# A change to a kernel

A Trainium2 kernel in raw Bass. Each change is traced through the code before it is run; then its result is given, and at the end why.

## The inputs

From the reference program:

~~~python
D_MODEL = 1024
BATCH = 1
SEQ = 256
DEPTH = 2
CTX_LEN = 256
GRID_W = 64
N_EVEN = (DEPTH + 1) // 2
N_ODD = DEPTH // 2
EPS = 1e-6
CONV_W = 3
SSD_HEADS = 8
SSD_HEAD_DIM = 64
SSD_INNER = SSD_HEADS * SSD_HEAD_DIM
SSD_GROUPS = 2
SSD_STATE = 64
SSD_CHUNK = 128
SSD_CONV_DIM = SSD_INNER + 2 * SSD_GROUPS * SSD_STATE
ATT_Q_HEADS = 8
ATT_KV_HEADS = 2
ATT_HEAD_DIM = 64
ATT_BLOCK = 128
WINDOW = 128
ROPE_THETA = 10000.0
ML_HEADS = 8
ML_QK_DIM = 64
ML_V_DIM = 128
ML_CHUNK = 128
ML_INNER = ML_HEADS * ML_V_DIM
ML_QKV = 2 * ML_HEADS * ML_QK_DIM + ML_INNER
N_EXPERTS = 16
N_GROUPS = 4
TOPK_GROUP = 1
TOP_K = 2
D_EXPERT = 512
EVEN_SIZES = (SSD_INNER, SSD_CONV_DIM, 2 * SSD_HEADS, ATT_Q_HEADS * ATT_HEAD_DIM, ATT_KV_HEADS * ATT_HEAD_DIM, ATT_KV_HEADS * ATT_HEAD_DIM)
EVEN_IN = sum(EVEN_SIZES)
EVEN_MIX = SSD_INNER + ATT_Q_HEADS * ATT_HEAD_DIM
ODD_SIZES = (ML_QKV, ML_INNER, 2 * ML_HEADS, 2 * ML_HEADS)
ODD_IN = sum(ODD_SIZES)
~~~

The reference program's inputs, by name, type and shape:

~~~text
x: float32 [1, 256, 1024]
c: float32 [1, 1024]
ctx: float32 [1, 256, 1024]
c_ctx: float32 [1024]
router_w: float32 [1024, 16]
router_b: float32 [16]
norm_mix: float32 [2, 1024]
norm_ffn: float32 [2, 1024]
w_mod: float32 [2, 1024, 6144]
b_mod: float32 [2, 6144]
ev_w_in: float32 [1, 1024, 2064]
ev_conv_w: float32 [1, 3, 768]
ev_conv_b: float32 [1, 768]
ev_dt_bias: float32 [1, 2, 8]
ev_a_log: float32 [1, 2, 8]
ev_d_skip: float32 [1, 8]
ev_ssd_norm: float32 [1, 512]
ev_q_norm: float32 [1, 64]
ev_k_norm: float32 [1, 64]
ev_sink: float32 [1, 8]
ev_w_out: float32 [1, 1024, 1024]
od_w_in: float32 [1, 1024, 3104]
od_conv_w: float32 [1, 3, 2048]
od_conv_b: float32 [1, 2048]
od_igate_b: float32 [1, 2, 8]
od_fgate_b: float32 [1, 2, 8]
od_head_norm: float32 [1, 1024]
od_w_out: float32 [1, 1024, 1024]
moe_w1: float32 [2, 16, 1024, 512]
moe_w3: float32 [2, 16, 1024, 512]
moe_w2: float32 [2, 16, 512, 1024]
~~~

## The kernel

This version passes the check below. Parts that the changes do not touch are left out, as marked.

~~~python
import concourse.bass as bass
from concourse import mybir
from concourse.alu_op_type import AluOpType as ALU
import numpy as np
F32 = mybir.dt.float32
BF16 = mybir.dt.bfloat16
U32 = mybir.dt.uint32
ACT = mybir.ActivationFunctionType
AX = mybir.AxisListType
P = 128
D = 1024
KD = D // P
NT = 4
TOK = NT * P
STREAM = 256
H = 8
DIR1 = 32
ROWS = DIR1 + H
PARTS = 2 * DIR1 + H
# ... lines 20 to 24 left out
QKV = 768
OD_CONV = 2048
OD_GATES = 3072
DV = 128
VA = DV + 1
# ... lines 30 to 34 left out
NSLOT = 4
# ... lines 36 to 40 left out
def tile_of(step, d):
    return step if d == 0 else (1, 0, 3, 2)[step]
def hybrid_program(nc, x, c, ctx, c_ctx, router_w, router_b, norm_mix, norm_ffn, w_mod, b_mod,
# ... lines 44 to 48 left out
    def S(name):
        if name not in sems:
            sems[name] = nc.alloc_semaphore(name)
        return sems[name]
    def counter():
        seen = {}
        def more(name, k=1):
# ... lines 56 to 62 left out
    cf = sb("cf", [P, const_f.shape[1]])
# ... lines 64 to 68 left out
    modrow = sb("modrow", [P, 512])
    mcol = sb("mcol", [P, 2, 48, 2])
# ... lines 71 to 76 left out
    hnorm = sb("hnorm", [P, D])
# ... lines 78 to 92 left out
    ident = cf[:, 0:P]
    eiota = cf[:, 128:144]
    edesc = cf[:, 144:160]
    tokid = cf[:, 160:164]
    ones = cf[:, 164:164 + P]
    cosb = cf[:, 292:292 + 128].rearrange("p (t n) -> p t n", t=2)
# ... lines 99 to 105 stand in the diff
    upper = cb[:, 2 * P:3 * P]
    decmask = [cb[:, 384 + 512 * d:384 + 512 * (d + 1)] for d in range(2)]
    iotab = cb[:, 2432:2432 + P]
    headsel = cb[0:PARTS, 2560 + 6 * NT:2560 + 6 * NT + H]
# ... lines 110 to 114 left out
    def view(at, shape, dt=F32):
        n = int(np.prod(shape))
        assert at + n <= AREA, (at + n, AREA)
        v = arena[:, at:at + n]
        names = "abcd"[:len(shape)]
        if len(shape) == 1:
            return v
        return v.rearrange(f"p ({' '.join(names)}) -> p {' '.join(names)}", **dict(zip(names, shape)))
# ... lines 123 to 125 left out
    xbcT = view(8192, [6, TOK])
# ... lines 127 to 129 left out
    btok = view(18432, [NT, P])
    cbT = view(18944, [2, NT, P])
    sq = view(19968, [4, TOK])
    tq = view(22016, [4, TOK])
    cq = view(24064, [NT, 4, ROWS])
    catT = hT
    grow_out = [view(7168, [D]), view(6144, [D])]
    grow_comb = [view(17408, [D]), view(18432, [D])]
# ... lines 138 to 146 stand in the diff
    eb = view(21504 + 160, [4, ROWS])
    qT = view(4096, [4, TOK])
    kT2 = view(6144, [2, TOK])
    kdup = view(7168, [NT, 4, 64])
# ... lines 151 to 158 left out
    psum = nc.alloc_psum_tensor("psum", [P, 8, 512], F32)
    def bank(b, n=512):
        return psum[:, b, 0:n]
# ... lines 162 to 168 left out
    FIRST = 4
# ... lines 170 to 202 left out
    pe_more, act_more, dve_more, pool_more, sp_more = (counter() for _ in range(5))
    pe, act, dve, pool, sp = nc.tensor, nc.scalar, nc.vector, nc.gpsimd, nc.sync
    def dve_step(ins):
        ins.then_inc(S("dve_step"), 1)
        dve.wait_ge(*dve_more("dve_step"))
    def act_step(ins):
        ins.then_inc(S("act_step"), 1)
        act.wait_ge(*act_more("act_step"))
    def pool_step(ins):
        ins.then_inc(S("pool_step"), 1)
# ... lines 213 to 249 left out
    def act_setup():
        act.wait_ge(*act_more("cols_ready"))
        act.activation(stat2[:, 0, 0:16], colsa[:, 32:48], ACT.Exp, scale=-1.0).then_inc(S("c_exp"), 1)
    def act_setup_rest():
        act.wait_ge(S("params"), PARAMS_IN)
        act.activation(rowpar[:, 4:5], rowpar[:, 1:2], ACT.Exp).then_inc(S("c_exp"), 1)
    def pe_setup():
        pe.wait_ge(S("first_params"), 16 * len(FIRST_PARAMS))
        pe.transpose(psum[:, 0, 0:16], rc[0:16, :], ident[0:16, 0:16]).then_inc(S("cols_full"), 1)
# ... lines 259 to 279 left out
    def dve_setup_rest():
# ... lines 281 to 287 left out
        dve_step(dve.tensor_scalar(rowpar[:, 4:5], rowpar[:, 4:5], -1.0, None, ALU.mult))
        dve_step(dve.tensor_scalar(qkw[:, 1:8, :], qkw[:, 0:1, :].broadcast_to([P, 7, 64]), 1.0, None, ALU.mult))
        dve_step(dve.tensor_scalar(qkw[:, 9, :], qkw[:, 8, :], 1.0, None, ALU.mult))
# ... lines 291 to 298 stand in the diff
            j = 32 * (k % 4)
            mm = pe.matmul(psum[j:j + 32, 7, :], spad[:, k, :], w[:, k, :], start=k < 4, stop=k >= 4)
# ... lines 301 to 308 stand in the diff
        pe_mod_cols(m)
    def act_mod(m):
        act.wait_ge(*act_more("mod_full"))
        if m > 0:
            act.wait_ge(*act_more("modcol_full"))
        act.activation(modrow[:], bank(7), ACT.Copy).then_inc(S("modrow_ready"), 1)
# ... lines 315 to 322 stand in the diff
        v2 = bcol[:, :, MODC * l + a:MODC * l + b]
        for s_ in range(2):
            dve.tensor_tensor(v[:, :, :, s_], v[:, :, :, s_], v2, ALU.add).then_inc(S("mod_done"), 1)
# ... lines 326 to 373 left out
    def act_evac_ht(l, which, tiles, k):
        act.wait_ge(*act_more("ht_full", 1 if k == 0 else 2))
        for dst, src, a, b in ht_halves(l, which, tiles, k):
            last = act.activation(dst, src, ACT.Identity, bias=b, scale=a)
        last.then_inc(S("ht_act"), 1)
# ... lines 379 to 387 left out
    def dve_norm_rows(l, which, tiles):
        dve.wait_ge(S("acol_ready"), ACOL_AFTER[l, which])
        for k in range(1, KD, 2):
            dve.wait_ge(*dve_more("ht_full", 2))
            for dst, src, a, b in ht_halves(l, which, tiles, k):
                last = dve.tensor_scalar(dst, src, a, b, ALU.mult, ALU.add)
            last.then_inc(S("ht_dve"), 1)
# ... lines 395 to 416 left out
    def pe_in_even():
        done, at = [], None
        for i, (kind, b, who) in enumerate(IN_EVEN):
# ... lines 420 to 422 left out
            bk = i % 6
            pos = EV0 + {"xbc": b // 4, "dt": 1, "kv": 2, "q": 3, "z": 4}[kind]
            if pos != at:
                weights_here(pos)
                at = pos
# ... lines 428 to 442 left out
    def act_in_even(*kinds):
        for i, (kind, b, who) in enumerate(IN_EVEN):
# ... lines 445 to 448 left out
            if kind == "xbc":
                ins = act.activation(raw[:, b, :, 1:STREAM + 1], src.rearrange("p (s n) -> p s n", s=2), ACT.Copy)
            elif kind == "kv":
                ins = act.activation(qkv[:, b, 512:QKV], src[:, 0:256], ACT.Copy)
            elif kind == "q":
                ins = act.activation(qkv[:, b, 0:512], src, ACT.Copy)
            else:
                ins = act.activation(zs[:, b, :], src, ACT.Silu)
            ins.then_inc(S("in_act"), 1)
    def act_conv():
        for b in range(6):
            act.wait_ge(*act_more("conv_ready"))
            act.activation(xbcT[:, b, :], xbcT[:, b, :], ACT.Silu).then_inc(S("conv_done"), 1)
    def dve_conv(dst, src, wcol, bcol):
        dst = dst.rearrange("p (s n) -> p s n", s=src.shape[1])
# ... lines 464 to 467 left out
    def dve_in_even():
# ... lines 469 to 481 left out
        for d in range(2):
            a = slice(DIR1 * d, DIR1 * d + H)
            last = dve.tensor_tensor(sq[a, 0, :], sq[a, 0, :], gtmp[a, :], ALU.add)
            dve_step(last) if d == 0 else last.then_inc(S("in_dve"), 1)
    qn = view(16384, [10, 64])
    def dve_qk_norm():
# ... lines 488 to 494 left out
        for t in range(NT):
            qk = qk_of(t)
# ... lines 497 to 522 left out
    def act_log1p_exp(e):
        act.wait_ge(*act_more("row_dve"))
        act.activation(e, e, ACT.Exp, scale=-1.0).then_inc(S("row_act"), 1)
# ... lines 526 to 530 left out
    def dve_true_order(dst, src, nq):
        dve_step(dve.tensor_copy(dst[0:DIR1, 0:nq, :], src[0:DIR1, 0:nq, :]))
        for q in range(nq):
            last = dve.tensor_copy(dst[DIR1:ROWS, q, :].rearrange("p (s n) -> p s n", s=2),
                                   src[DIR1:ROWS, q, :].rearrange("p (s n) -> p s n", s=2)[:, :, ::-1])
            dve_step(last) if q < nq - 1 else last.then_inc(S("tq_ready"), 1)
# ... lines 537 to 541 left out
    def pool_split(i, a, b, rest, parts):
        pool.wait_ge(S("dg_ready"), 2 * i + 1)
        for d in range(2):
            pool_step(pool.memset(parts[d][0:PARTS], 0.0))
        for d in range(2):
# ... lines 547 to 549 left out
            last = pool.tensor_tensor(parts[d][2 * DIR1:PARTS], rest[src], b[src], ALU.subtract)
            last.then_inc(S("pool_step" if d == 0 else "dg_ready"), 1)
            if d == 0:
                pool.wait_ge(*pool_more("pool_step"))
        pool.wait_ge(S("dg_ready"), 2 * i + 2)
# ... lines 555 to 560 left out
    def dve_ssd_rows():
# ... lines 562 to 568 left out
        for st in range(4):
# ... lines 570 to 576 left out
        dve.tensor_tensor(dg[0:ROWS, :, :], ETOT.unsqueeze(2).broadcast_to([ROWS, 4, ROWS]),
                          ident[0:ROWS, 0:ROWS].unsqueeze(1).broadcast_to([ROWS, 4, ROWS]), ALU.mult
                          ).then_inc(S("dg_ready"), 1)
    def act_ssd_rows():
# ... lines 581 to 585 left out
        for st in range(4):
            act.activation(d_[:, P * st:P * st + P], x0[:, P * st:P * st + P], ACT.Exp, scale=-1.0, bias=TOT[:, st:st + 1])
        act.activation(ETOT, TOT, ACT.Exp).then_inc(S("row_act"), 1)
    def pe_ssd_prepare():
# ... lines 590 to 597 left out
        for g in range(2):
            if g:
                pe.wait_ge(*pe_more("xs_ready", 1))
# ... lines 601 to 604 left out
        pe.wait_ge(*pe_more("xs_ready", 3))
# ... lines 606 to 612 left out
        pe.wait_ge(S("dg_ready"), 1)
        pe.matmul(bank(3, 4 * ROWS), ones[0:ROWS, :], dg[0:ROWS, :, :].rearrange("p s r -> p (s r)"), start=True, stop=True
                  ).then_inc(S("pre_full"), 1)
    def act_ssd_prepare():
        act.wait_ge(S("qk_normed"), 1)
        for t in range(NT):
            act.wait_ge(*act_more("pre_full"))
            act.activation(xs[:, t, :], bank(t), ACT.Copy).then_inc(S("xs_ready"), 1)
# ... lines 621 to 628 stand in the diff
        dve_step(dve.tensor_copy(cbT[:, 0].rearrange("p t n -> p (t n)"), bank(5)))
        dve.wait_ge(*dve_more("pre_full", 1))
# ... lines 631 to 646 stand in the diff
    def colq(t, q, d):
        return cq[:, t, q, DIR1 * d:DIR1 * d + H].unsqueeze(2).broadcast_to([P, H, 64])
    def heads(v):
        return v.rearrange("p (h n) -> p h n", h=H)
    SSD_MODS = [1] * 8
    SSD_MOD0 = [FIRST + sum(SSD_MODS[:i]) for i in range(8)]
    OUT_MOD = FIRST + sum(SSD_MODS)
# ... lines 654 to 666 stand in the diff
                pe.matmul(bank(g), identb, decmask[d], start=True, stop=False)
                for h in range(4):
                    r = 4 * g + h
# ... lines 670 to 712 stand in the diff
                pool.wait_ge(*pool_more("ydiag_full"))
# ... lines 714 to 771 stand in the diff
            dve.tensor_tensor(ysum[:, t, :], ysum[:, t, :], zs[:, t, :], ALU.mult).then_inc(S("yz_ready"), 1)
        dve_mod(OUT_MOD)
        dve.wait_ge(*dve_more("sum_ready", NT))
        dve_rstd(NT, SSD_IN)
        for t in range(NT):
            dve.scalar_tensor_tensor(ysum[:, t, :], ysum[:, t, :], stat2[:, 1, t:t + 1], ssdn[:], ALU.mult, ALU.mult
                                     ).then_inc(S("cat_ready"), 1)
    def act_ssd_out():
        for t in range(NT):
            act.wait_ge(*act_more("yz_ready"))
            act.activation(zs[:, t, :], ysum[:, t, :], ACT.Square, accum_out=stat[:, t:t + 1]).then_inc(S("sum_ready"), 1)
        act_mod(OUT_MOD)
        act_rstd(NT)
        for t in range(NT):
            act.wait_ge(*act_more("cat_full"))
            act.activation(catT[:, 0:4, P * t:P * t + P], bank(t).rearrange("p (b n) -> p b n", b=4), ACT.Copy
# ... lines 788 to 794 stand in the diff
            pe.wait_ge(*pe_more("cat_ready"))
            for b in range(4):
                mm = pe.transpose(psum[:, t, P * b:P * b + P], ysum[:, t, P * b:P * b + P], ident)
# ... lines 798 to 800 left out
    def dve_att_prepare():
        dve.wait_ge(S("cat_full"), NT)
        for g in range(2):
            last = dve.tensor_copy(kdup[:, :, 2 * g:2 * g + 2, :],
                                   qkv[:, :, 512 + 64 * g:576 + 64 * g].unsqueeze(2).broadcast_to([P, NT, 2, 64]))
            dve_step(last) if g == 0 else last.then_inc(S("qk_ready"), 1)
# ... lines 807 to 886 left out
    def act_att():
# ... lines 888 to 901 left out
        for i, (t, h) in enumerate(ATT):
# ... lines 903 to 907 left out
            act.activation(ESINK[:, i:i + 1], brd[:, 8 + h:9 + h], ACT.Exp, bias=NM[:, i:i + 1]).then_inc(S("sum_ready"), 1)
# ... lines 909 to 976 left out
    vaug = view(13328, [NT, H, VA])
    og = view(17456, [2, D])
# ... lines 979 to 981 left out
    hacc = view(4096, [2, D])
    qk = view(6144, [2, H, P])
    state = [view(19504 + 516 * d, [4, VA]) for d in range(2)]
    wto = [[view(20536 + 512 * g, [4, P]) for g in range(2)],
           [view(512 * g, [4, P]) for g in range(2)]]
    qe = [view(10768, [4, P]), view(1024, [4, P])]
    ktil = view(9232, [512])
    num = view(9744, [D])
    coq = rt[:, 0:NT * 3 * ROWS].rearrange("p (t q r) -> p t q r", t=NT, q=3)
    spb = rt[:, 480:600].rearrange("p (s r) -> p s r", s=3)
    dgo = rt[:, 600:720].rearrange("p (s r) -> p s r", s=3)
    den = rt[:, 720:744].rearrange("p (j h) -> p j h", j=3)
    chain = rt[:, 744:784].rearrange("p (j s) -> p j s", j=10)
    spb2 = rt[:, 784:808].rearrange("p (s r) -> p s r", s=3)
# ... lines 996 to 1001 left out
    def pe_in_odd():
        w = slot(OD0, 32)
        weights_here(OD0)
        pe_gates(0, [(w, H * q) for q in range(4)], (range(KD), range(KD))).then_inc(S("in_full"), 2)
# ... lines 1006 to 1015 left out
        at = None
        for j, (kind, b) in enumerate(IN_ODD):
# ... lines 1018 to 1025 left out
            if pos != at:
                weights_here(pos)
                at = pos
# ... lines 1029 to 1050 left out
    def act_in_odd():
# ... lines 1052 to 1059 left out
        for j, (kind, b) in enumerate(IN_ODD):
# ... lines 1061 to 1067 left out
            bk = (j + 2) % 4
            if kind == "q":
                act.activation(rawo[:, j % 4, 1, 1:STREAM + 1], bank(bk, STREAM), ACT.Copy).then_inc(S("raw_ready"), 1)
# ... lines 1071 to 1080 left out
    def dve_in_odd():
        dve_step(dve.memset(sqo[0:ROWS, :, :], 0.0))
        for side in (0, STREAM + 1):
            last = dve.memset(rawo[:, :, :, side:side + 1], 0.0)
            dve_step(last) if side == 0 else last.then_inc(S("raw_cleared"), 1)
        dve_step(dve.memset(vaug[:, :, :, DV:VA], 1.0))
        dve.wait_ge(S("in_full"), EVEN_FILLS + 2)
        for q, par in ((0, 2), (1, 3)):
            for d in range(2):
                a = slice(DIR1 * (2 * q + d), DIR1 * (2 * q + d) + H)
                ins = dve.tensor_scalar(sqo[DIR1 * d:DIR1 * d + H, q, :], psum[a, 0, :], rowpar[a, par:par + 1], None, ALU.add)
                dve_step(ins) if d == 0 else ins.then_inc(S("gates_read"), 1)
        dve.wait_ge(S("gates_read"), 2)
        dve_log1p_abs(rows(sqo, 1), rows(sqo, 2))
        def tok(j):
# ... lines 1096 to 1098 left out
            dst = ktok[:, :, P * b:P * b + P] if kind == "k" else vaug[:, :, b, 0:DV]
            dve.tensor_copy(dst, src).then_inc(S("tok_done"), 1)
# ... lines 1101 to 1123 left out
    def dve_od_rows():
# ... lines 1125 to 1128 left out
        for st in range(4):
# ... lines 1130 to 1132 left out
        for st in range(4):
# ... lines 1134 to 1138 left out
        for st in range(3):
# ... lines 1140 to 1146 left out
        for st in (2, 3):
# ... lines 1148 to 1152 left out
        for q in (b, w4, d5):
            last = dve.memset(q[:, 0:STREAM], 0.0)
            dve_step(last) if q is not d5 else last.then_inc(S("row_dve"), 1)
    def dve_od_rows_end():
# ... lines 1157 to 1160 left out
        dve.tensor_tensor(dgo[0:ROWS, :, :], SPA[:, 0:3].unsqueeze(2).broadcast_to([ROWS, 3, ROWS]),
                          ident[0:ROWS, 0:ROWS].unsqueeze(1).broadcast_to([ROWS, 3, ROWS]), ALU.mult
                          ).then_inc(S("dg_ready"), 1)
    def act_od_rows():
        v, f, b, w4, d5 = (rows(sqo, q) for q in range(5))
        act.wait_ge(*act_more("row_dve"))
        for st in range(3):
            a = slice(P * st, P * st + P)
            act.activation(f[:, a], v[:, a], ACT.Exp, bias=DEL[:, st:st + 1])
        act.activation(w4, w4, ACT.Exp, scale=-1.0)
        act.activation(d5, d5, ACT.Exp)
        act.activation(SPA[:, 0:3], SPA[:, 0:3], ACT.Exp).then_inc(S("row_act"), 1)
    def pe_ml_prepare():
# ... lines 1174 to 1180 left out
        pe.wait_ge(S("dg_ready"), 3)
# ... lines 1182 to 1184 left out
        for n in range(4):
            t, odd = n // 2, n % 2
            for h in range(4):
                hh = 2 * h + odd
# ... lines 1189 to 1192 left out
    def dve_ml_prepare():
# ... lines 1194 to 1200 left out
        for lo in range(2):
            a = slice(64 * lo, 64 * lo + 64)
            for d in range(2):
                dve_step(dve.tensor_copy(spb2[a, :, 4 * d:4 * d + 4], spb[a, :, DIR1 * d + lo:DIR1 * d + H:2]))
        for n in range(4):
            dve.wait_ge(*dve_more("pre_full"))
            last = dve.tensor_scalar(qk[:, n // 2].rearrange("p (h o) n -> p o h n", o=2)[:, n % 2],
                                     bank(3 + n).rearrange("p (h n) -> p h n", h=4), 0.125, None, ALU.mult)
# ... lines 1209 to 1215 stand in the diff
            t = tile_of(st, d)
            if n:
                pe.wait_ge(*pe_more("qe_ready"))
            for b in range(4):
                for lo in range(2):
                    r = 2 * b + lo
                    mm = pe.matmul(psum[64 * lo:64 * lo + 64, 6, P * b:P * b + P],
                                   headsel[:, r:r + 1].broadcast_to([PARTS, 64]),
                                   ml_parts[d][0:PARTS, 1, P * (t - 2):P * (t - 1)], start=True, stop=True)
            mm.then_inc(S("einter_full"), 1)
            for g in range(2):
                if n:
                    pe.wait_ge(*pe_more("arg_ready"))
                pe.matmul(bank(4 + g), identb, decmask[d], start=True, stop=False)
                for h in range(4):
                    r = 4 * g + h
# ... lines 1232 to 1281 stand in the diff
            dve.scalar_tensor_tensor(heads(ktil), heads(ktok[:, t, :]), 0.125,
                                     coq[:, t, 1, DIR1 * d:DIR1 * d + H].unsqueeze(2).broadcast_to([P, H, 64]),
                                     ALU.mult, ALU.mult).then_inc(S("ktil_ready"), 1)
        def weights(n):
            st, d = SSD_ITER[4 + n]
            t = tile_of(st, d)
            dve.wait_ge(*dve_more("einter_full"))
            dve.tensor_tensor(qe[n % 2], qTo[:, :, P * (t - 2):P * (t - 1)], bank(6).rearrange("p (b n) -> p b n", b=4), ALU.mult
                              ).then_inc(S("qe_ready"), 1)
            for g in range(2):
                dve.wait_ge(*dve_more("dec_full"))
# ... lines 1293 to 1341 stand in the diff
        for i in range(4):
            for g in range(2):
                act.wait_ge(*act_more("arg_ready"))
                act.activation(wto[i % 2][g], wto[i % 2][g], ACT.Exp).then_inc(S("exp_ready"), 1)
    OUT_ORDER = [1, 0]
    def dve_ml_out(t):
        dve_step(dve.tensor_tensor(num, hacc[:, t, :], hacc[:, t, :], ALU.mult))
        dve_step(dve.tensor_reduce(stat[:, 0:H], num.rearrange("p (h n) -> p h n", h=H), AX.X, ALU.add))
        dve_rstd(H, DV)
        rstd = stat2[:, 1, 0:H]
        dve_step(dve.tensor_scalar(rstd, rstd, 0.5, None, ALU.mult))
        v = hacc[:, t, :]
# ... lines 1354 to 1360 stand in the diff
                for b in range(4):
                    mm = pe.transpose(psum[:, 2 * t + half, P * b:P * b + P], hacc[:, t, 512 * half + P * b:512 * half + P * b + P], ident)
                mm.then_inc(S("cat_full"), 1)
        pe.wait_ge(*pe_more("cat_act", 4))
    def act_ml_out():
        for t in OUT_ORDER:
# ... lines 1367 to 1413 left out
        for bk, g0, g1 in ((3, 0, 4), (2, 4, 6)):
# ... lines 1415 to 1418 left out
    def act_router(l, tiles):
# ... lines 1420 to 1423 left out
        act.activation(modrow[:, 0:n], bank(4, n), ACT.Copy).then_inc(S("srow_ready"), 1)
        act.wait_ge(*act_more("neg_ready"))
        v = rtv(0, [NT, E])[:, 0:len(tiles), :]
        act.activation(v, v, ACT.Exp, scale=-1.0).then_inc(S("sig_exp"), 1)
# ... lines 1428 to 1435 left out
        act.activation(lrow[:, 5, :].rearrange("p (h n) -> p h n", h=2),
                       psum[0:3 * E, 7, 0:HALF].unsqueeze(1).broadcast_to([3 * E, 2, HALF]), ACT.Copy).then_inc(S("lrow_ready"), 1)
# ... lines 1438 to 1449 left out
        p1, e1, q1, r1_, one = (rtv(600 + 8 * j, [2, NT])[:, :, 0:n] for j in range(5))
# ... lines 1451 to 1497 left out
        for bk, g0, g1 in ((3, 0, 4), (2, 4, 6)):
# ... lines 1499 to 1706 left out
        dst = ring[:, pos % NSLOT, 0:src.shape[1] * src.shape[2]].rearrange("p (k n) -> p k n", k=src.shape[1])
# ... lines 1708 to 1716 left out
        at = {}
# ... lines 1718 to 1759 left out
    def extra_rounds(eng, l, tiles, body, ahead=None):
# ... lines 1761 to 1771 left out
    XPOS = [MOE_BASE[l] + IN_RING for l in range(2)]
# ... lines 1773 to 1786 left out
    def pool_extra(l, tiles):
# ... lines 1788 to 1791 left out
        def body(r, e, n):
            pool.tensor_copy(idxg[:, 0:1], idx[:, bass.ds(r * E + e, 1)])
            pool.tensor_copy(idxg[:, 1:2], idy[:, bass.ds(r * E + e, 1)]).then_inc(extra(l, "turn"), 1)
# ... lines 1795 to 1800 left out
            pool.wait_ge(extra(l, "yout"), last)
# ... lines 1802 to 1870 left out
    def dve_combine(l, tiles):
        dve.wait_ge(S("grow_done"), GROW_AFTER[l][1])
        for i, t in enumerate(tiles):
# ... lines 1874 to 1877 left out
            last = i == len(tiles) - 1
# ... lines 1879 to 1888 left out
    with nc.Block() as block:
# ... lines 1890 to 2009 left out
        def _(eng):
# ... lines 2011 to 2037 left out
            pe_router(1, LAT)
            pe_moe(1)
            pe_extra(1, LAT)
# ... lines 2041 to 2048 stand in the diff
    f[:, 144:160] = E - np.arange(E)
    f[:, 160:164] = np.arange(P)[:, None] + P * np.arange(NT)
    f[:, 164:292] = 1.0
    n = 16
    inv = 10000.0 ** (-np.arange(n, dtype=np.float32) / n)
# ... lines 2054 to 2062 left out
        for part, scale in enumerate((token, token, choice)):
# ... lines 2064 to 2070 left out
    for j in range(2):
        at = 2560 + 3 * NT * j
# ... lines 2073 to 2091 left out
def kernel(**inputs):
# ... lines 2093 to 2095 left out
    arrays, args = {}, []
    const_f, const_b = constants()
    for name, a in [(n, inputs[n]) for n in INPUTS] + [("const_f", const_f), ("const_b", const_b)]:
        a = np.ascontiguousarray(a)
        arrays[f"in_{name}"] = a
        args.append(nc.dram_tensor(f"in_{name}", a.shape, mybir.dt.from_np(a.dtype), kind="ExternalInput").ap())
    args.append(nc.dram_tensor("out_x", (1, STREAM, D), F32, kind="ExternalOutput").ap())
# ... lines 2103 to 2105 left out
~~~

## The check

Each version is built for the chip and then run in the instruction-level simulator with its race detector on. The run must end, and the outputs must be finite and agree with the reference within bounds. A version can fail by a data race, a semaphore race, a deadlock, NaN or inf, wrong values, a read of memory that it has not written, or a refusal by the build. The simulator fills memory that was never written with NaN and refuses most reads of bytes that still belong to an earlier tile.

## Change 1, to the kernel above

~~~diff
--- before.py
+++ after.py
@@ -99,7 +99,6 @@
     sinb = cf[:, 420:420 + 128].rearrange("p (t n) -> p t n", t=2)
     listsum = cf[0:3 * E, 548:596].rearrange("p (l e) -> p l e", l=3)
     listadd = cf[:, 596:602]
-    streamsel = cf[:, 618:620]
     earlier = cf[:, 602:618].rearrange("p (i j) -> p i j", i=4)
     identb = cb[:, 0:P]
     onesb = cb[:, P:2 * P]
@@ -138,9 +137,8 @@
     ysum = view(4096, [NT, SSD_IN])
     xdt = [view(6144, [512]), view(0, [512])]
     xdd = [view(6656, [512]), view(512, [512])]
-    wts = [[view(at + 512 * g, [4, P]) for g in range(2)] for at in (19968, 22016)]
-    sbd = [view(7168 + 256 * d, [256]) for d in range(2)]
-    eb2 = view(23040, [3, 2, 4])
+    wts = [view(19968 + 512 * i, [4, P]) for i in range(2)]
+    sbd = [view(7168 + 512 * d, [512]) for d in range(2)]
     gtmp = view(4096 + 3200, [TOK])
     yoff = view(20992, [512])
     dg = view(21504, [4, ROWS])
@@ -291,8 +289,6 @@
     def mod_pos(m):
         return m if m < FIRST else m + 5
     def pe_mod_rows(m):
-        if m > 0:
-            pe.wait_ge(S("mcol_done"), m)
         weights_here(mod_pos(m))
         w = slot(mod_pos(m), 512)
         for k in range(KD):
@@ -301,8 +297,10 @@
         mm.then_inc(S("mod_full"), 1)
     def pe_mod_cols(m):
         pe.wait_ge(*pe_more("modrow_ready"))
+        if m > 0:
+            pe.wait_ge(*pe_more("mcol_done"))
         for b in range(4):
-            mm = pe.matmul(psum[:, 7, 2 * b:2 * b + 2], modrow[:, P * b:P * b + P], streamsel, start=True, stop=True)
+            mm = pe.transpose(psum[:, 6, P * b:P * b + P], modrow[:, P * b:P * b + P], ident)
         mm.then_inc(S("modcol_full"), 1)
     def pe_mod(m):
         pe_mod_rows(m)
@@ -315,8 +313,9 @@
     def dve_mod(m):
         l, ch = MODS[m]
         dve.wait_ge(*dve_more("modcol_full"))
-        dve.tensor_copy(mcol[:, l, 4 * ch:4 * ch + 4, :], bank(7, 8).rearrange("p (b r) -> p b r", b=4)
-                        ).then_inc(S("mcol_done"), 1)
+        dve.tensor_reduce(mcol[:, l, 4 * ch:4 * ch + 4, :],
+                          bank(6).rearrange("p (b g r) -> p b r g", b=4, g=4)[:, :, 0:2, :], AX.X, ALU.add
+                          ).then_inc(S("mcol_done"), 1)
     def dve_mod_bias(l, a, b):
         dve.wait_ge(S("mcol_done"), MODC * l + b)
         v = mcol[:, l, 4 * a:4 * b, :].rearrange("p (n b) s -> p b n s", b=4)
@@ -621,8 +620,7 @@
         act.wait_ge(*act_more("pre_full", 6))
         act.activation(eb.rearrange("p s r -> p (s r)"), bank(3, 4 * ROWS), ACT.Copy).then_inc(S("xs_ready"), 1)
     def dve_ssd_prepare():
-        for d in range(2):
-            dve_step(dve.memset(sbd[d], 0.0))
+        dve_step(dve.memset(sbd[0], 0.0))
         dve.wait_ge(*dve_more("pre_full", 5))
         dve_step(dve.tensor_copy(btok.rearrange("p t n -> p (t n)"), bank(4)))
         dve.wait_ge(*dve_more("pre_full", 1))
@@ -631,16 +629,11 @@
         dve_step(dve.tensor_copy(cbT[:, 1].rearrange("p t n -> p (t n)"), bank(0)))
         for j in range(2):
             dve.wait_ge(*dve_more("pre_full"))
-            ins = dve.tensor_copy(cq[:, 2 * j:2 * j + 2].rearrange("p t q r -> p (t q r)"), bank(1 + j, 320))
-            dve_step(ins) if j == 0 else ins.then_inc(S("ssd_prepared"), 1)
-        dve.wait_ge(S("ssd_prepared"), 1)
+            dve_step(dve.tensor_copy(cq[:, 2 * j:2 * j + 2].rearrange("p t q r -> p (t q r)"), bank(1 + j, 320)))
         dve.wait_ge(*dve_more("pre_full", 1))
         dve.wait_ge(S("xs_ready"), 5)
-    def dve_ssd_rest():
-        for g in range(2):
-            a = slice(64 * g, 64 * g + 64)
-            for d in range(2):
-                dve_step(dve.tensor_copy(eb2[a, :, d, :], eb[a, 0:3, DIR1 * d + 4 * g:DIR1 * d + 4 * g + 4]))
+        dve.memset(sbd[1], 0.0).then_inc(S("ssd_prepared"), 1)
+        dve.wait_ge(S("ssd_prepared"), 1)
         dve_step(dve.tensor_tensor(ysum.rearrange("p t (h n) -> p t h n", h=H), xs.rearrange("p t (h n) -> p t h n", h=H),
                           brd[:, 0:8].unsqueeze(1).unsqueeze(3).broadcast_to([P, NT, H, 64]), ALU.mult))
     SSD_ITER = [(st, d) for st in range(4) for d in range(2)]
@@ -654,13 +647,21 @@
     ATT = [(t, h) for t in range(NT) for h in range(H)]
     ATT_LEFT = 2 * MODC - OUT_MOD - 1
     ATT_MOD = {(len(ATT) // ATT_LEFT) * (j + 1) - 1: OUT_MOD + 1 + j for j in range(ATT_LEFT)}
-    yoff_psum = psum.rearrange("p b n -> p (b n)")[:, 3 * 512 + 256:4 * 512 + 256]
-    def ydiag_bank(i):
-        return 2 if i % 2 == 0 else 6
     def pe_ssd():
-        def decays(i):
-            st, d = SSD_ITER[i]
+        pe.wait_ge(S("ssd_prepared"), 1)
+        pe.wait_ge(S("dg_ready"), 2)
+        for i, (st, d) in enumerate(SSD_ITER):
             t = tile_of(st, d)
+            if st > 0:
+                pe.wait_ge(S("state_done"), i - 1)
+                if st > 1 or d > 0:
+                    pe.wait_ge(S("yoff_done"), i - 2)
+                pe.matmul(bank(3), xbcT[:, 5, P * t:P * t + P], sbd[d], start=True, stop=True).then_inc(S("yoff_full"), 1)
+            pe.wait_ge(*pe_more("xdt_ready"))
+            if st < 3:
+                if i:
+                    pe.wait_ge(S("state_done"), i)
+                pe.matmul(bank(4), btok[:, t, :], xdd[i % 2], start=True, stop=True).then_inc(S("state_full"), 1)
             for g in range(2):
                 if i:
                     pe.wait_ge(*pe_more("arg_ready"))
@@ -670,43 +671,23 @@
                     mm = pe.matmul(psum[:, g, P * h:P * h + P], headsel[:, r:r + 1].broadcast_to([PARTS, P]),
                                    ssd_parts[d][0:PARTS, P * t:P * t + P], start=False, stop=h == 3)
                 mm.then_inc(S("dec_full"), 1)
-        pe.wait_ge(S("dg_ready"), 2)
-        pe.wait_ge(S("ssd_prepared"), 1)
-        decays(0)
-        for i, (st, d) in enumerate(SSD_ITER):
-            t = tile_of(st, d)
-            if st > 0:
-                pe.wait_ge(S("state_done"), i - 1)
-                if st > 1 or d > 0:
-                    pe.wait_ge(S("yoff_done"), i - 2)
-                for g in range(2):
-                    a = slice(64 * g, 64 * g + 64)
-                    mm = pe.matmul(yoff_psum[:, 256 * g:256 * g + 256], xbcT[a, 5, P * t:P * t + P], sbd[d][a, :], start=True, stop=True)
-                mm.then_inc(S("yoff_full"), 1)
-            pe.wait_ge(*pe_more("xdt_ready"))
-            if st < 3:
-                if i:
-                    pe.wait_ge(S("state_done"), i)
-                for g in range(2):
-                    mm = pe.matmul(psum[64 * g:64 * g + 64, 5, 0:256], btok[:, t, 64 * g:64 * g + 64],
-                                   xdd[i % 2][:, 256 * g:256 * g + 256], start=True, stop=True)
-                mm.then_inc(S("state_full"), 1)
-            if i < 7:
-                decays(i + 1)
             pe_mod_rows(SSD_MOD0[i])
-            if i > 1:
-                pe.wait_ge(S("ydiag_done"), i - 1)
+            pe_mod_cols(SSD_MOD0[i])
+            if SSD_MODS[i] > 1:
+                pe_mod_rows(SSD_MOD0[i] + 1)
+            if i:
+                pe.wait_ge(*pe_more("ydiag_done"))
             for g in range(2):
                 pe.wait_ge(*pe_more("wts_ready"))
                 for h in range(4):
                     hh = 4 * g + h
-                    mm = pe.matmul(psum[:, ydiag_bank(i), 64 * hh:64 * hh + 64], wts[i % 2][g][:, h, :],
-                                   xdt[i % 2][:, 64 * hh:64 * hh + 64], start=True, stop=True)
+                    mm = pe.matmul(psum[:, 2, 64 * hh:64 * hh + 64], wts[g][:, h, :], xdt[i % 2][:, 64 * hh:64 * hh + 64],
+                                   start=True, stop=True)
             mm.then_inc(S("ydiag_full"), 1)
-            pe_mod_cols(SSD_MOD0[i])
+            if SSD_MODS[i] > 1:
+                pe_mod_cols(SSD_MOD0[i] + 1)
     def pool_ssd():
         pool.wait_ge(S("ssd_prepared"), 1)
-        pool.wait_ge(S("xs_ready"), 4)
         for i, (st, d) in enumerate(SSD_ITER):
             t = tile_of(st, d)
             if i >= 2:
@@ -714,58 +695,47 @@
             pool_step(pool.tensor_tensor(heads(xdd[i % 2]), heads(xs[:, t, :]), colq(t, 3, d), ALU.mult))
             pool.tensor_tensor(heads(xdt[i % 2]), heads(xs[:, t, :]), colq(t, 2, d), ALU.mult).then_inc(S("xdt_ready"), 1)
     def act_ssd():
-        def exps(i):
+        for i in range(8):
             for g in range(2):
                 act.wait_ge(*act_more("arg_ready"))
-                act.activation(wts[i % 2][g], wts[i % 2][g], ACT.Exp).then_inc(S("exp_ready"), 1)
-        exps(0)
-        for i in range(8):
-            act_mod(SSD_MOD0[i])
-            if i < 7:
-                exps(i + 1)
+                act.activation(wts[g], wts[g], ACT.Exp).then_inc(S("exp_ready"), 1)
+            for j in range(SSD_MODS[i]):
+                act_mod(SSD_MOD0[i] + j)
     def dve_ssd():
-        def args(i):
-            st, d = SSD_ITER[i]
+        for i, (st, d) in enumerate(SSD_ITER):
             t = tile_of(st, d)
-            if i > 1:
-                dve.wait_ge(S("ydiag_full"), i - 1)
+            if st > 0:
+                dve.wait_ge(*dve_more("yoff_full"))
+                dve.tensor_tensor(heads(yoff), heads(bank(3)), colq(t, 1, d), ALU.mult).then_inc(S("yoff_done"), 1)
+                dve.wait_ge(*dve_more("yoff_done"))
+                dve_step(dve.tensor_tensor(ysum[:, t, :], ysum[:, t, :], yoff, ALU.add))
+            if st < 3:
+                dve.wait_ge(*dve_more("state_full"))
+                for g in range(2):
+                    a = slice(64 * g, 64 * g + 64)
+                    v = sbd[d][a, 256 * g:256 * g + 256]
+                    col = DIR1 * d + 4 * g
+                    dve_step(dve.tensor_tensor(v.rearrange("p (h n) -> p h n", h=4), v.rearrange("p (h n) -> p h n", h=4),
+                                               eb[a, st, col:col + 4].unsqueeze(2).broadcast_to([64, 4, 64]), ALU.mult))
+                    last = dve.tensor_tensor(v, v, psum[a, 4, 256 * g:256 * g + 256], ALU.add)
+                    dve_step(last) if g == 0 else last.then_inc(S("state_done"), 1)
             for g in range(2):
                 dve.wait_ge(*dve_more("dec_full"))
-                dve.tensor_tensor(wts[i % 2][g], bank(g).rearrange("p (h n) -> p h n", h=4),
+                if i and g == 0:
+                    dve.wait_ge(S("ydiag_full"), i)
+                dve.tensor_tensor(wts[g], bank(g).rearrange("p (h n) -> p h n", h=4),
                                   cq[:, t, 0, DIR1 * d + 4 * g:DIR1 * d + 4 * g + 4].unsqueeze(2).broadcast_to([P, 4, P]),
                                   ALU.subtract).then_inc(S("arg_ready"), 1)
-        def diagonal(i):
-            t = tile_of(*SSD_ITER[i])
-            dve.wait_ge(S("ydiag_full"), i + 1)
-            dve.tensor_tensor(ysum[:, t, :], ysum[:, t, :], bank(ydiag_bank(i)), ALU.add).then_inc(S("ydiag_done"), 1)
-            dve.wait_ge(S("ydiag_done"), i + 1)
-        args(0)
-        dve_ssd_rest()
-        for i, (st, d) in enumerate(SSD_ITER):
-            t = tile_of(st, d)
             for g in range(2):
                 dve.wait_ge(*dve_more("exp_ready"))
-                dve.tensor_tensor(wts[i % 2][g], wts[i % 2][g], cbT[:, g, t, :].unsqueeze(1).broadcast_to([P, 4, P]), ALU.mult
+                dve.tensor_tensor(wts[g], wts[g], cbT[:, g, t, :].unsqueeze(1).broadcast_to([P, 4, P]), ALU.mult
                                   ).then_inc(S("wts_ready"), 1)
-            if st > 0:
-                dve.wait_ge(*dve_more("yoff_full"))
-                dve.tensor_tensor(heads(yoff), heads(yoff_psum), colq(t, 1, d),
-                                  ALU.mult).then_inc(S("yoff_done"), 1)
-            if st < 3:
-                v = sbd[d].rearrange("p (h n) -> p h n", h=4)
-                dve_step(dve.tensor_tensor(v, v, eb2[:, st, d, :].unsqueeze(2).broadcast_to([P, 4, 64]), ALU.mult))
-                dve.wait_ge(*dve_more("state_full"))
-                dve.tensor_tensor(sbd[d], sbd[d], bank(5, 256), ALU.add).then_inc(S("state_done"), 1)
-                dve.wait_ge(*dve_more("state_done"))
-            if i < 7:
-                args(i + 1)
-            if st > 0:
-                dve.wait_ge(*dve_more("yoff_done"))
-                dve_step(dve.tensor_tensor(ysum[:, t, :], ysum[:, t, :], yoff, ALU.add))
-            if i:
-                diagonal(i - 1)
             dve_mod(SSD_MOD0[i])
-        diagonal(7)
+            dve.wait_ge(*dve_more("ydiag_full"))
+            dve.tensor_tensor(ysum[:, t, :], ysum[:, t, :], bank(2), ALU.add).then_inc(S("ydiag_done"), 1)
+            if SSD_MODS[i] > 1:
+                dve_mod(SSD_MOD0[i] + 1)
+            dve.wait_ge(*dve_more("ydiag_done"))
     def dve_ssd_out():
         dve.wait_ge(S("in_act"), 18)
         for t in range(NT):
@@ -788,7 +758,7 @@
                            ).then_inc(S("cat_act"), 1)
     def pe_ssd_out():
         pe.wait_ge(*pe_more("arg_ready", 2))
-        pe.wait_ge(S("ydiag_done"), 8)
+        pe.wait_ge(*pe_more("ydiag_done"))
         pe.wait_ge(S("yoff_done"), 6)
         pe_mod(OUT_MOD)
         for t in range(NT):
@@ -1209,7 +1179,8 @@
             dve_step(last) if n < 3 else last.then_inc(S("ml_prepared"), 1)
         dve.wait_ge(S("ml_prepared"), 1)
     def sprod(i, b):
-        return psum[:, 2 * (i % 2) + b // 2, VA * (b % 2):VA * (b % 2) + VA]
+        bk = (3, 7) if i % 2 == 0 or i == 5 else (0, 1)
+        return psum[:, bk[b // 2], VA * (b % 2):VA * (b % 2) + VA]
     def pe_ml():
         def decays(n):
             st, d = SSD_ITER[4 + n]
@@ -1232,50 +1203,54 @@
                     mm = pe.matmul(psum[:, 4 + g, P * h:P * h + P], headsel[:, r:r + 1].broadcast_to([PARTS, P]),
                                    ml_parts[d][0:PARTS, 0, P * (t - 2):P * (t - 1)], start=False, stop=h == 3)
                 mm.then_inc(S("dec_full"), 1)
-        def keep_busy():
+        def keep_busy(bk):
             for _ in range(2):
-                pe.matmul(bank(7), identb, decmask[0], start=True, stop=True)
+                pe.matmul(bank(bk), identb, decmask[0], start=True, stop=True)
+        def state_products(i):
+            st, d = SSD_ITER[i]
+            t = tile_of(st, d)
+            pe.wait_ge(*pe_more("ktil_ready"))
+            if i >= 2:
+                pe.wait_ge(S("sstate_done"), i if i == 5 else i - 1)
+            for b in range(4):
+                for lo in range(2):
+                    mm = pe.matmul(sprod(i, b)[64 * lo:64 * lo + 64], ktil[:, P * b + 64 * lo:P * b + 64 * lo + 64],
+                                   vaug[:, t, 2 * b + lo, :], start=True, stop=True)
+            mm.then_inc(S("sprod_full"), 1)
         pe.wait_ge(S("ml_prepared"), 1)
         pe.wait_ge(S("dg_ready"), 4)
         decays(0)
-        n_state = 0
-        for i, (st, d) in enumerate(SSD_ITER):
+        for i in range(4):
+            keep_busy(2)
+            state_products(i)
+        decays(1)
+        for n in range(4):
+            i = 4 + n
+            st, d = SSD_ITER[i]
             t = tile_of(st, d)
-            if st >= 2:
-                n = i - 4
-                if n == 0:
-                    decays(1)
-                keep_busy()
-                pe.wait_ge(S("qe_ready"), n + 1)
-                pe.wait_ge(S("sstate_done"), n_state)
-                if n:
-                    pe.wait_ge(S("num_done"), n)
-                for h in (0, 2, 4, 6, 1, 3, 5, 7):
-                    if h in (0, 4):
-                        keep_busy()
-                        pe.wait_ge(*pe_more("wts_ready"))
-                    a = 64 * (h % 2)
-                    b, j = 2 * (h % 2) + h // 6, h // 2 % 3
-                    o = psum[:, b, VA * j:VA * j + VA]
-                    pe.matmul(o, wto[n % 2][h // 4][:, h % 4, :], vaug[:, t, h, :], start=True, stop=False)
-                    mm = pe.matmul(o, qe[n % 2][a:a + 64, h // 2, :], state[d][a:a + 64, h // 2, :], start=False, stop=True)
-                mm.then_inc(S("num_full"), 1)
-                if n < 2:
-                    decays(n + 2)
+            if n < 2:
+                keep_busy(2) if n == 0 else None
+            else:
+                pe.wait_ge(S("sstate_done"), 6)
+                keep_busy(3)
+            pe.wait_ge(S("qe_ready"), n + 1)
+            pe.wait_ge(S("sstate_done"), max(i - 1, 4))
+            for h in range(H):
+                if h in (0, 4):
+                    pe.wait_ge(*pe_more("wts_ready"))
+                if n and h in (0, 3):
+                    pe.wait_ge(S("num_done"), 2 * n - 1 + (h > 0))
+                a = 64 * (h % 2)
+                o = psum[:, h // 3, VA * (h % 3):VA * (h % 3) + VA]
+                pe.matmul(o, wto[n % 2][h // 4][:, h % 4, :], vaug[:, t, h, :], start=True, stop=False)
+                mm = pe.matmul(o, qe[n % 2][a:a + 64, h // 2, :], state[d][a:a + 64, h // 2, :], start=False, stop=True)
+                if h in (2, 7):
+                    mm.then_inc(S("num_full"), 1)
             if st < 3:
-                keep_busy()
-                pe.wait_ge(*pe_more("ktil_ready"))
-                if st == 2:
-                    pe.wait_ge(S("num_done"), d + 1)
-                elif i >= 2:
-                    pe.wait_ge(S("sstate_done"), i - 1)
-                for b in range(4):
-                    for lo in range(2):
-                        mm = pe.matmul(sprod(i, b)[64 * lo:64 * lo + 64], ktil[:, P * b + 64 * lo:P * b + 64 * lo + 64],
-                                       vaug[:, t, 2 * b + lo, :], start=True, stop=True)
-                mm.then_inc(S("sprod_full"), 1)
-                n_state += 1
-    NUM_BANKS = [(0, slice(0, 5, 2)), (1, slice(6, 7, 2)), (2, slice(1, 6, 2)), (3, slice(7, 8, 2))]
+                state_products(i)
+            if n < 2:
+                decays(n + 2)
+    NUM_PARTS = [[(0, slice(0, 3))], [(1, slice(3, 6)), (2, slice(6, 8))]]
     def dve_ml():
         def keys(st, d):
             t = tile_of(st, d)
@@ -1293,49 +1268,66 @@
                 dve.tensor_tensor(wto[n % 2][g], bank(4 + g).rearrange("p (h n) -> p h n", h=4),
                                   coq[:, t, 0, DIR1 * d + 4 * g:DIR1 * d + 4 * g + 4].unsqueeze(2).broadcast_to([P, 4, P]),
                                   ALU.add).then_inc(S("arg_ready"), 1)
+        def decayed(n):
+            t = tile_of(*SSD_ITER[4 + n])
+            for g in range(2):
+                dve.wait_ge(*dve_more("exp_ready"))
+                dve.tensor_tensor(wto[n % 2][g], wto[n % 2][g], qk[:, t - 2, 4 * g:4 * g + 4, :], ALU.mult
+                                  ).then_inc(S("wts_ready"), 1)
+        def results(n, part):
+            st, d = SSD_ITER[4 + n]
+            t = tile_of(st, d)
+            banks = NUM_PARTS[part]
+            hs = slice(banks[0][1].start, banks[-1][1].stop)
+            dve.wait_ge(S("num_full"), 2 * n + part + 1)
+            def of_bank(bk, h):
+                nh = h.stop - h.start
+                return bank(bk, nh * VA).rearrange("p (h n) -> p h n", h=nh)
+            for bk, h in banks:
+                dve_step(dve.tensor_copy(den[:, 0, h], of_bank(bk, h)[:, :, DV]))
+            dve_step(dve.tensor_scalar(den[:, 1, hs], den[:, 0, hs], -1.0, None, ALU.mult))
+            dve_step(dve.tensor_tensor(den[:, 0, hs], den[:, 0, hs], den[:, 1, hs], ALU.max))
+            dve_step(dve.tensor_tensor(den[:, 0, hs], den[:, 0, hs], coq[:, t, 2, DIR1 * d + hs.start:DIR1 * d + hs.stop], ALU.max))
+            dve_step(dve.reciprocal(den[:, 0, hs], den[:, 0, hs]))
+            dst = hacc[:, t - 2, :] if d == first_dir(t) else num
+            for bk, h in banks:
+                last = dve.tensor_tensor(dst.rearrange("p (h n) -> p h n", h=H)[:, h], of_bank(bk, h)[:, :, 0:DV],
+                                         den[:, 0, h].unsqueeze(2).broadcast_to([P, h.stop - h.start, DV]), ALU.mult)
+                dve_step(last) if (bk, h) != banks[-1] else last.then_inc(S("num_done"), 1)
+        def new_state(i):
+            st, d = SSD_ITER[i]
+            dve.wait_ge(S("sprod_full"), i + 1)
+            if i < 5:
+                keys(*SSD_ITER[i + 1])
+            for b in range(4):
+                v = state[d][:, b, :]
+                last = dve.scalar_tensor_tensor(v, v, spb2[:, st, 4 * d + b:4 * d + b + 1], sprod(i, b), ALU.mult, ALU.add)
+                dve_step(last) if b != 3 else last.then_inc(S("sstate_done"), 1)
+            dve.wait_ge(*dve_more("sstate_done"))
         keys(0, 0)
         weights(0)
-        for i, (st, d) in enumerate(SSD_ITER):
+        for i in range(4):
+            new_state(i)
+        for n in range(4):
+            st, d = SSD_ITER[4 + n]
             t = tile_of(st, d)
-            if st >= 2:
-                n = i - 4
-                for g in range(2):
-                    dve.wait_ge(*dve_more("exp_ready"))
-                    dve.tensor_tensor(wto[n % 2][g], wto[n % 2][g], qk[:, t - 2, 4 * g:4 * g + 4, :], ALU.mult
-                                      ).then_inc(S("wts_ready"), 1)
-                if n < 3:
-                    weights(n + 1)
-                if n < 2:
-                    dve_step(dve.scalar_tensor_tensor(og[:, n, :], og[:, n, :], 1.0, hnorm[:], ALU.add, ALU.mult))
-                if n == 3:
-                    dve_ml_out(OUT_ORDER[0])
-                dve.wait_ge(S("num_full"), n + 1)
-                for b, hs in NUM_BANKS:
-                    nh = len(range(*hs.indices(H)))
-                    dve_step(dve.tensor_copy(den[:, 0, hs], bank(b, nh * VA).rearrange("p (h n) -> p h n", h=nh)[:, :, DV]))
-                dve_step(dve.tensor_scalar(den[:, 1, :], den[:, 0, :], -1.0, None, ALU.mult))
-                dve_step(dve.tensor_tensor(den[:, 0, :], den[:, 0, :], den[:, 1, :], ALU.max))
-                dve_step(dve.tensor_tensor(den[:, 0, :], den[:, 0, :], coq[:, t, 2, DIR1 * d:DIR1 * d + H], ALU.max))
-                dve_step(dve.reciprocal(den[:, 0, :], den[:, 0, :]))
-                dst = hacc[:, t - 2, :] if d == first_dir(t) else num
-                for b, hs in NUM_BANKS:
-                    nh = len(range(*hs.indices(H)))
-                    last = dve.tensor_tensor(dst.rearrange("p (h n) -> p h n", h=H)[:, hs],
-                                             bank(b, nh * VA).rearrange("p (h n) -> p h n", h=nh)[:, :, 0:DV],
-                                             den[:, 0, hs].unsqueeze(2).broadcast_to([P, nh, DV]), ALU.mult)
-                    dve_step(last) if b < 3 else last.then_inc(S("num_done"), 1)
-                dve.wait_ge(*dve_more("num_done"))
-                if d != first_dir(t):
-                    dve_step(dve.tensor_tensor(hacc[:, t - 2, :], hacc[:, t - 2, :], num, ALU.add))
+            if n == 0:
+                decayed(0)
+            if n < 3:
+                weights(n + 1)
+            if n < 2:
+                dve_step(dve.scalar_tensor_tensor(og[:, n, :], og[:, n, :], 1.0, hnorm[:], ALU.add, ALU.mult))
+            if n == 3:
+                dve_ml_out(OUT_ORDER[0])
+            results(n, 0)
+            if n < 3:
+                decayed(n + 1)
+            results(n, 1)
+            dve.wait_ge(S("num_done"), 2 * n + 2)
+            if d != first_dir(t):
+                dve_step(dve.tensor_tensor(hacc[:, t - 2, :], hacc[:, t - 2, :], num, ALU.add))
             if st < 3:
-                dve.wait_ge(S("sprod_full"), i + 1)
-                if i < 5:
-                    keys(*SSD_ITER[i + 1])
-                for b in range(4):
-                    v = state[d][:, b, :]
-                    last = dve.scalar_tensor_tensor(v, v, spb2[:, st, 4 * d + b:4 * d + b + 1], sprod(i, b), ALU.mult, ALU.add)
-                    dve_step(last) if b != 3 else last.then_inc(S("sstate_done"), 1)
-                dve.wait_ge(*dve_more("sstate_done"))
+                new_state(4 + n)
     def first_dir(t):
         return 0 if t == 2 else 1
     def act_ml():
@@ -1354,7 +1346,7 @@
         dve_step(dve.tensor_tensor(heads(v), heads(v), rstd.unsqueeze(2).broadcast_to([P, H, DV]), ALU.mult))
         dve.tensor_tensor(v, v, og[:, t, :], ALU.mult).then_inc(S("cat_ready"), 1)
     def pe_ml_out():
-        pe.wait_ge(S("num_done"), 4)
+        pe.wait_ge(S("num_done"), 8)
         for t in OUT_ORDER:
             pe.wait_ge(*pe_more("cat_ready"))
             for half in range(2):
@@ -2041,8 +2033,7 @@
             pe_grow(1, 1, (0,))
     return len(sems)
 def constants():
-    f = np.zeros((P, 620), np.float32)
-    f[:, 618:620] = np.arange(P)[:, None] % DIR1 == np.arange(2)
+    f = np.zeros((P, 618), np.float32)
     f[:, 602:618] = np.where(np.tri(4, k=-1), -2e-38, np.where(np.eye(4), 1e30, 0.0)).reshape(1, 16)
     f[:, 0:P] = np.eye(P)
     f[:, 128:144] = np.arange(E)
~~~

### Trace

1. Hunks in order.
 - `streamsel` and const_f columns 618:620 are dropped.
 - `wts` becomes one pair (19968, 20480); `sbd` becomes two 512-wide views at 7168 and 7680; `eb2` is gone.
 - `pe_mod_rows` loses its `mcol_done` wait. `pe_mod_cols` gains one and transposes into bank 6. `dve_mod` reduces bank 6 into `mcol`.
 - `dve_ssd_prepare`: the `sbd[1]` memset moves last and carries `ssd_prepared`; the `ysum` init moves in; `dve_ssd_rest` goes.
 - SSD loops lose their lookahead: decays in banks 0/1, ydiag 2, yoff 3, state 4. Pool drops its `xs_ready` wait. `pe_ssd_out` counts `ydiag_done`.
 - mLSTM: `sprod` uses banks (3,7) or (0,1), numerators use banks 0-2, and `num_full`/`num_done` step twice per n. `pe_ml_out` waits for 8.

2. Modulation values. Bank 7 holds partial rows at partitions 32j+s. A transpose of each 128-column block puts them at columns 32g+r of block b. `rearrange("p (b g r) -> p b r g", b=4, g=4)[:, :, 0:2, :]` is [P,4,2,4]; the X reduction gives [P,4,2], the shape of `mcol[:, l, 4*ch:4*ch+4, :]`. This is the same sum that `streamsel` (p % 32 == s) formed. The transpose is fp32 into PSUM, and VectorE reads one PSUM input, both legal.

3. Does removing `mcol_done` from `pe_mod_rows` leave bank 7 open? Its only reader in the new form is `act.activation(modrow[:], bank(7), ...)`, and `pe_mod_cols(m-1)` waits `modrow_ready` before PE reaches rows m. Bank 6 is read by `dve_mod(m-1)`; `pe_more("mcol_done")` at m asks for exactly m. `modrow` is guarded by ACT's `modcol_full` wait. All three buffers are closed.

4. Other users of bank 6 while mods run. Input projections use `bk = i % 6`, so 6 and 7 are free there. The SSD ydiag use of bank 6 is removed. The attention lines and the initial norm lines are left out, so their banks cannot be read here.

5. SSD arena. `wts` spans 19968..20992, `yoff` 20992..21504, `dg` to 21664, `eb` to 21824: no overlap among these. `sbd` spans 7168..8192, between `xdd[0]` (ends 7168) and `xbcT` (8192). `gtmp` covers 7296..7808, so `sbd[1]` touches its end. That memset comes after all `pre_full` waits and `xs_ready` 5, and the old memset already covered 7296..7680 of `gtmp` earlier. Remaining occupants of 7808..8192 are not printed, except `kdup`, `grow_out[0]` and `qk`; `kdup` is written after `cat_full`.

6. `ysum` init is now ahead of `dg_ready` 2. Could Pool's split still read 4096..6144? Its row operands are not printed. `sq` and `tq` lie at 19968 and above; `wts` overwrites `sq` only after `dec_full`, which follows PE's `dg_ready` 2 wait. The readable lines show no conflict.

7. SSD algebra. `sbd[d]` is zeroed, and only rows 64g with columns 256g are updated, so `xbcT[:, 5]` against the whole of `sbd[d]` yields per-group products side by side. `btok[:, t, :]` by `xdd` gives 128x512, of which the diagonal blocks are added. `eb[a, st, col:col+4]` with col = 32d+4g equals what `eb2` held. Operand partitions match (64g on all).

8. SSD trips.
 - i=0: no yoff; state into bank 4; DVE updates, `state_done` 1.
 - i=2: PE waits `state_done` 1 (i=0, d=0 updated), fills bank 3; the state matmul waits `state_done` 2, so bank 4 is read.
 - i=7: `state_done` 6, `yoff_done` 5, no state.
 - `arg_ready`: i=1 asks 1,2; i=7 asks 13,14; `pe_ssd_out` asks 16.
 - `ydiag_done`: i=7 asks 7, then 8.
 
 Bank 2 is thus read before each rewrite.

9. Same-engine hazards on VectorE, since the Trainium skill's Vector page says the drain does not make a read-after-write safe. The last `sbd` write only increments `state_done`. The next DVE use at i+2 follows `yoff_full`, issued by PE after `state_done` i+1; ordered. `wts[g]` product to next subtract: PE's `wts_ready`, then `ydiag_full` i. `ysum` adds are waited through `dve_step` and `ydiag_done`. `sbd[1]` zeroing is waited through `ssd_prepared`.

10. Pool without `xs_ready` 4: DVE waits `xs_ready` 5 before the increment of `ssd_prepared`, so it is implied. Reuse of `xdd`/`xdt` at i=2 waits `ydiag_full` 1, after the state matmul in PE's order.

11. SSD deadlock? PE i: yoff, state, decays, mod rows, cols, ydiag. ACT: two exps, then mod. DVE: yoff, state, args, products, mod, ydiag. cols(i) needs ACT's copy, which needs DVE's args, which need decays already issued. No cycle.

12. mLSTM state phase. `sprod` i=0,2 in (3,7), i=1,3 in (0,1). i=2 waits `sstate_done` 1. `keys` rewrites `ktil` after `sprod_full`. `weights(0)` needs `decays(0)`, issued first.

13. n=0: PE waits `sstate_done` 4, so banks 0,1 are free. h=2 increments `num_full` to 1 and DVE reads bank 0 while PE writes 1 and 2; banks are disjoint. The PSUM page's collision rule is met. Each head's start/stop pair ends before the next start in its bank.

14. n=1: h=0 waits `num_done` 1 (bank 0 read), h=3 waits 2 (banks 1,2 read). Product 5 in (3,7) waits `sstate_done` 5, since product 4 used the same banks. n=2,3: `keep_busy(3)` waits `sstate_done` 6, h=0 and h=3 wait 3,4 and 5,6.

15. Buffers `wto`, `qe`: `weights(2)` rewrites slot 0 at n=1 after `num_full` 2 was waited. `decayed(n+1)` follows `weights(n+1)`. `state[0]` at `new_state(4)` follows `sprod_full` 5, after the numerators read it. `den` parts use disjoint heads, and `num_done` 2n+2 closes before reuse. `num` as scratch in `dve_ml_out(1)` at n=3 is stepped first; `hacc[1]` was finished at n=2.

16. mLSTM progress: `decays(2)` needs `qe_ready` 2 and `arg_ready` of `weights(1)`, both before `results(0,0)` on DVE; `decays(3)` needs those of `weights(2)`. `pe_ml_out` at 8 equals four times two.

17. Weighing: no printed line breaks order, value or legality. The riskiest access is bank 6 in modulation, guarded by `pe_more("mcol_done")`; its sharing with unprinted attention code is the residual doubt. The expectation is a pass.

Verdict before the run: it passes the check (chance of passing: 86 in 100).

### Result

The version failed with a data race.

~~~text
PsumBankConflict: PSUM bank conflict (core 0): PE WRITE(psum) and the earlier PE WRITE(psum) both use PSUM bank 0, partitions 0-31, and nothing orders them: the earlier instruction is PE instruction #2076 and engine PE is only synchronized with PE instructions through #2054. PSUM collision: two Tensor Engine matmuls from different row tiles (stationary operands at SBUF partitions 0 and 64, tiling mode 64x128) write the same PSUM bank quadrant (partitions 0-127 and 0-127) without ordering. The PE array runs different row tiles of one tiling mode concurrently; on trn2 this is NRT error 1004 (PSUM_COLLISION) at 4 or more fp32 columns per matmul and silently wrong sums at 1-2 columns.
Prior Instruction I-9303 :  PE Matmult out=[dt.float32@psum_set:[[4096, 128], [1, 129]]] in=[dt.float32@arena_set+19504:[[25600, 64], [1, 129]], dt.float32@arena_set+10768:[[25600, 64], [1, 128]]] start_tensor_calc=False stop_tensor_calc=True tile_size=(64, 128) tile_position=(0, 0) 
Current Instruction I-9305 :  PE Matmult out=[dt.float32@psum_set+129:[[4096, 128], [1, 129]]] in=[dt.float32@arena_set+1657904:[[25600, 64], [1, 129]], dt.float32@arena_set+1649168:[[25600, 64], [1, 128]]] start_tensor_calc=False stop_tensor_calc=True tile_size=(64, 128) tile_position=(64, 0) 
~~~

## Trying a fix

The message names two `qe`/`state` matmuls of `pe_ml`: h=0 (I-9303, rows 0-63) and h=1 (I-9305, rows 64-127, output at column 129). Both write bank 0, because the change places heads with `psum[:, h // 3, ...]`. The old order and `b = 2 * (h % 2) + h // 6` gave each parity its own banks. Queue order does not separate different row tiles of one mode. The same slip joins heads 1-2, 3-4, 4-5 and 6-7. A repair must have PE wait for the earlier head's completion inside each bank. Splitting by parity instead needs four banks, since four heads take 516 columns, so five self-waits per n keep the three-bank layout and its two parts. Heads 2-3 and 5-6 change bank and need none.

~~~diff
--- before.py
+++ after.py
@@ -1244,7 +1244,11 @@
                 o = psum[:, h // 3, VA * (h % 3):VA * (h % 3) + VA]
                 pe.matmul(o, wto[n % 2][h // 4][:, h % 4, :], vaug[:, t, h, :], start=True, stop=False)
+                if h % 3:
+                    pe.wait_ge(*pe_more("num_tile"))
                 mm = pe.matmul(o, qe[n % 2][a:a + 64, h // 2, :], state[d][a:a + 64, h // 2, :], start=False, stop=True)
                 if h in (2, 7):
                     mm.then_inc(S("num_full"), 1)
+                elif h != 5:
+                    mm.then_inc(S("num_tile"), 1)
             if st < 3:
                 state_products(i)
~~~

Heads 0, 1, 3, 4 and 6 increment `num_tile`; heads 1, 2, 4, 5 and 7 wait for it, five each per n and 20 in all. Every wait follows its increment on PE, so none can block. Reuse of a bank at the next n is ordered through `num_done`. `num_full` keeps its counts. One semaphore is added, and a later fault that this one hid remains possible, chiefly in unprinted code after the mLSTM. Chance of passing: 84 in 100.

The patched version passed the check.

The patched version was not run on a chip. The patch cures the fault: PE waits for the earlier row tile's completion in each shared bank. It keeps the three-bank layout. "A repair must have PE wait" is too strong, as separate banks also serve. "None can block" is false: each wait holds PE until completion, but cannot deadlock.

## Why change 1 failed

The deciding rule is in the message and on the Trainium skill's PSUM page: different row tiles may not write one bank at the same time, and software must order them. Before the change, placement by head parity alone protected these writes. Head 1's full-height `wto` matmul stands between the two reported matmuls, and the check reports the pair all the same. The failing version was not run on a chip either, so what a chip does with this pair is not shown here.

The trace in hindsight. Step 13 went wrong: "Each head's start/stop pair ends before the next start in its bank." It took issue order as enough between TensorE writes and applied the collision rule only to PE against DVE, so its "The PSUM page's collision rule is met" is false as well. Row tiles were never worked out, although `a = 64 * (h % 2)` beside `h // 3` shows them.

The removed lines pointed at it: `for h in (0, 2, 4, 6, 1, 3, 5, 7)` with `b, j = 2 * (h % 2) + h // 6, h // 2 % 3`. Of the numerators' placement, step 1 recorded only banks 0-2, without asking what the old placement protected. Step 17's "no printed line breaks order" falls with it; the patched version supplies that order.

To carry over. When a change moves matmul outputs between PSUM banks, list for each bank the row tile (start partition and row count) of every stationary operand whose matmul writes it; writes from two different row tiles of one tiling mode into one bank and quadrant need ordering beyond TensorE issue order, or separate banks.
